# A change to a kernel

A Trainium2 kernel in Tile. Each change is traced through the code before it is run; then its result is given, and at the end why.

## The inputs

From the reference program:

~~~python
D_MODEL = 1024
BATCH = 1
SEQ = 256
DEPTH = 2
GLA_HEADS = 4
GLA_VW = D_MODEL // 2
GLA_DV = GLA_VW // GLA_HEADS
GLA_KW = GLA_VW // 2
GLA_DK = GLA_KW // GLA_HEADS
GLA_LORA = 16
GLA_TAU = 16.0
GLA_CHUNK = 64
RWKV_W = D_MODEL - GLA_VW
RWKV_HEAD = 64
RWKV_HEADS = RWKV_W // RWKV_HEAD
RWKV_W_LORA = 32
RWKV_A_LORA = 32
RWKV_G_LORA = 96
RWKV_LNX_EPS = 64e-5
ATT_HEADS = 8
ATT_HEAD = D_MODEL // ATT_HEADS
IDX_HEADS = 8
IDX_DIM = 64
TOPK_MAX = 256
Q_BLOCK = 128
ROPE_THETA = 10000.0
NEG = -1e30
PEER_HEADS = 8
PEER_DKEY = 128
PEER_NKEYS = 128
PEER_N_EXPERTS = PEER_NKEYS * PEER_NKEYS
PEER_TOPK = 16
PEER_TOKEN_BLOCK = 128
DN_ALPHA = (2 * DEPTH) ** 0.25
DN_BETA = (8 * DEPTH) ** -0.25
LN_EPS = 1e-5
N_EVEN = (DEPTH + 1) // 2
N_ODD = DEPTH // 2
GLA_SPLITS = (GLA_KW, GLA_KW, GLA_VW, GLA_VW, GLA_LORA)
RWKV_SPLITS = (RWKV_W, RWKV_W, RWKV_W, RWKV_W_LORA, RWKV_A_LORA, RWKV_G_LORA)
GLA_IN = sum(GLA_SPLITS)
RWKV_IN = sum(RWKV_SPLITS)
F32 = jnp.float32
def setup_inputs(seed: int = 0) -> dict:
    key = jax.random.key(seed)
    ks = iter(jax.random.split(key, 32))
    def nrm(shape, scale):
        return jax.random.normal(next(ks), shape, F32) * scale
    E, O, L, D = N_EVEN, N_ODD, DEPTH, D_MODEL
    return {
        'x': nrm((BATCH, SEQ, D), 1.0),
        'even_w_in': nrm((E, D, EVEN_IN), D ** -0.5),
        'gla_a_w2': nrm((E, GLA_LORA, GLA_KW), GLA_LORA ** -0.5),
        'gla_a_b': nrm((E, GLA_KW), 0.1),
        'gla_norm_g': 1.0 + nrm((E, GLA_DV), 0.05),
        'rwkv_mu': jax.random.uniform(next(ks), (E, RWKV_IN), F32, 0.0, 1.0),
        'rwkv_w0': jax.random.uniform(next(ks), (E, RWKV_W), F32, -6.5, -1.5),
        'rwkv_w2': nrm((E, RWKV_W_LORA, RWKV_W), 0.1 * RWKV_W_LORA ** -0.5),
        'rwkv_a0': nrm((E, RWKV_W), 0.1),
        'rwkv_a2': nrm((E, RWKV_A_LORA, RWKV_W), 0.5 * RWKV_A_LORA ** -0.5),
        'rwkv_g2': nrm((E, RWKV_G_LORA, RWKV_W), 2.0 * RWKV_G_LORA ** -0.5),
        'rwkv_k_k': 0.85 + nrm((E, RWKV_W), 0.05),
        'rwkv_k_a': 1.0 + nrm((E, RWKV_W), 0.05),
        'rwkv_r_k': nrm((E, RWKV_HEADS, RWKV_HEAD), 0.1),
        'rwkv_lnx_g': 1.0 + nrm((E, RWKV_W), 0.05),
        'rwkv_lnx_b': nrm((E, RWKV_W), 0.02),
        'even_w_out': nrm((E, D, D), DN_BETA * D ** -0.5),
        'odd_w_in': nrm((O, D, ODD_IN), D ** -0.5),
        'odd_w_out': nrm((O, D, D), DN_BETA * D ** -0.5),
        'mix_ln_g': 1.0 + nrm((L, D), 0.05),
        'mix_ln_b': nrm((L, D), 0.02),
        'peer_w_q': nrm((L, D, PEER_HEADS * PEER_DKEY), D ** -0.5),
        'peer_sub_keys': nrm((L, PEER_HEADS, 2, PEER_NKEYS, PEER_DKEY // 2), (PEER_DKEY // 2) ** -0.5),
        'peer_u': nrm((L, PEER_N_EXPERTS, D), D ** -0.5),
        'peer_v': nrm((L, PEER_N_EXPERTS, D), DN_BETA * PEER_HEADS ** -0.5),
        'ffn_ln_g': 1.0 + nrm((L, D), 0.05),
        'ffn_ln_b': nrm((L, D), 0.02),
    }
def setup_inputs(seed=0):
    import zlib
    import numpy as np
    out = dict(_drawn_inputs(seed))
    spreads = {}
    factors = {'gla_a_b': 4.795,
     'gla_norm_g': 4.148,
     'rwkv_w2': 8.0,
     'rwkv_a0': 3.375,
     'rwkv_k_k': 3.316,
     'rwkv_k_a': 2.895,
     'rwkv_lnx_g': 3.068,
     'rwkv_lnx_b': 5.055}
    for name, (base, spread) in spreads.items():
        noise = np.random.default_rng([zlib.crc32(name.encode()), seed]).standard_normal(out[name].shape)
        drawn = base * np.exp(spread * noise) if base else spread * noise
        out[name] = __import__('jax').numpy.asarray(drawn.astype(out[name].dtype))
    for name, factor in factors.items():
        out[name] = (out[name] * factor).astype(out[name].dtype)
    return out
~~~

## The kernel

This version passes the check below. Parts that the changes do not touch are left out, as marked.

~~~python
import math
from contextlib import ExitStack
import numpy as np
import concourse.bass as bass
import concourse.tile as tile
from concourse import mybir
from concourse._compat import with_exitstack
F32 = mybir.dt.float32
F32R = mybir.dt.float32r
U32 = mybir.dt.uint32
I32 = mybir.dt.int32
BF16 = mybir.dt.bfloat16
F16 = mybir.dt.float16
AF = mybir.ActivationFunctionType
OP = mybir.AluOpType
AX = mybir.AxisListType
PSUM = bass.MemoryType.PSUM
P = 128
T = 256
D = 1024
NE = 16384
HP = 8
SQ2 = math.sqrt(2.0)
KAPPA = math.exp(-0.5)
NEG = -1e30
MARK = -3e38
LN_EPS = 1e-5
LNX_EPS = 64e-5
CAND = ((0, 2, 16), (2, 2, 8), (4, 4, 4), (8, 8, 1))
NC = sum(na * nb for _, na, nb in CAND)
RATE = 1.65
GATE = 2.0 ** 15
TAIL = 8
HELD = 6
AHEAD = 84
CUT = 72
START = 50
PC = {}
def _cols():
    n = 0
    for name, w in (("w0", 4), ("a0", 4), ("kk", 4), ("ka", 4), ("rk", 4), ("lg", 4), ("lb", 4), ("mu", 14),
                    ("ab", 2), ("gn", 1)):
        PC[name] = n
        n += w
    return n
NPC = _cols()
MC = 1344 + T + 3 * P
DC = 4 * P + 6 * T
def ap(t, offset, dims):
    return bass.AP(tensor=t.tensor, offset=t.offset + offset, ap=dims)
class Core:
    def __init__(self, ctx, tc, a, stop):
        self.tc, self.nc, self.a, self.stop = tc, tc.nc, a, stop
        self.last = False
        pool = lambda name, bufs, **k: ctx.enter_context(tc.tile_pool(name=name, bufs=bufs, **k))
        self.const = pool("const", 1)
        self.raw = pool("raw", 3)
        self.hl = pool("hl", 3)
        self.xp = pool("xp", 1)
        self.small = pool("small", 2)
        self.acc_ps = pool("acc", 4, space=PSUM)
        self.w_ps = pool("wps", 4, space=PSUM)
        self.dram = pool("dram", 1, space=bass.MemoryType.DRAM)
    def load_raw(self, src):
        t = self.raw.tile([P, 1024], F32, name="raw")
        self.nc.sync.dma_start(t, src)
        return t
    def col_tile(self, w, i):
        return ap(w, i * P * 1024, [[1024, P], [1, 1024]])
    def row_tile(self, w, i):
        return ap(w, i * P * D, [[D, P], [1, D]])
    def split(self, src, h=None, l=None):
        raw = self.load_raw(src)
        if h is None:
            h = self.hl.tile([P, 1024], F32R, name="wh")
            l = self.hl.tile([P, 1024], F32R, name="wl")
        self.nc.scalar.copy(h, raw)
        self.nc.vector.tensor_sub(l, raw, h.bitcast(F32))
        return h, l
    def tiles(self, src, w, n):
        for i in range(n):
            yield self.split(src(w, i))
    def proj(self, out, h, l, xh, xl):
        mm = self.nc.tensor.matmul
        for k in range(8):
            s = slice(k * P, (k + 1) * P)
            mm(out, h[:, s], xh[:, k], start=k == 0, stop=False)
            mm(out, h[:, s], xl[:, k], start=False, stop=False)
            mm(out, l[:, s], xh[:, k], start=False, stop=k == 7)
    def accum(self, acc, ch, cl, vh, vl, first, last, tbs=(0, 1), dhs=(0, 1)):
        mm = self.nc.tensor.matmul
        for tb in tbs:
            c = slice(tb * P, (tb + 1) * P)
            for n, (x, y) in enumerate(((ch, vh), (ch, vl), (cl, vh))):
                for dh in dhs:
                    mm(acc[tb * 2 + dh], x[:, c], y[:, dh * 512:(dh + 1) * 512],
                       start=first and n == 0, stop=last and n == 2)
    def wps(self):
        return self.w_ps.tile([P, 512], F32, name="wps")
    def aps(self):
        return self.acc_ps.tile([P, 512], F32, name="acc")
    def accs(self):
        return [self.aps() for _ in range(4)]
    def consts(self):
        nc, a = self.nc, self.a
        c = self.const.tile([P, 3 * P + 16], F32, name="cst")
        nc.sync.dma_start(c, a["cst"])
        self.ident = c[:, 0:P]
        self.iota = self.const.tile([P, P, 4], F16, name="iota")
        nc.gpsimd.tensor_copy(self.iota, c[:, P:2 * P].unsqueeze(2).to_broadcast([P, P, 4]))
        self.ones = c[:, 2 * P:3 * P]
        self.iota16 = self.const.tile([P, 16, 16], BF16, name="iota16")
        nc.gpsimd.tensor_copy(self.iota16, c[:, 3 * P:3 * P + 16].unsqueeze(2).to_broadcast([P, 16, 16]))
        e = self.const.tile([P, 2], F32, name="eps")
        nc.vector.memset(e[:, 0:1], LN_EPS)
        nc.vector.memset(e[:, 1:2], LNX_EPS)
        self.eps = e
    def load_x(self):
        self.x = self.xp.tile([P, 2, D], F32, name="x")
        for tb in range(2):
            self.nc.sync.dma_start(self.x[:, tb], ap(self.a["x"], tb * P * D, [[D, P], [1, D]]))
            self.transpose_x(tb)
    def transpose_x(self, tb):
        nc = self.nc
        if tb == 0:
            self.xh = self.xp.tile([P, 8, T], F32R, name="xh")
            self.xl = self.xp.tile([P, 8, T], F32R, name="xl")
        for g in range(2):
            p = self.wps()
            for k in range(4):
                nc.tensor.transpose(p[:, k * P:(k + 1) * P],
                                    self.x[:, tb, (g * 4 + k) * P:(g * 4 + k + 1) * P], self.ident)
            o = (slice(None), slice(g * 4, g * 4 + 4), slice(tb * P, (tb + 1) * P))
            pv = p.rearrange("p (k t) -> p k t", k=4)
            nc.scalar.copy(self.xh[o], pv)
            nc.vector.tensor_sub(self.xl[o], pv, self.xh[o].bitcast(F32))
    def load_ln(self, row, dst):
        self.nc.sync.dma_start(dst, ap(self.a["ln"], row * 2 * D, [[0, P], [1, 2 * D]]))
        self.gb = dst
    def finish(self, acc, tb):
        V, S = self.nc.vector, self.nc.scalar
        x = self.x[:, tb]
        st = self.small.tile([P, 12], F32, name="st")
        ag = self.small.tile([P, 4], F32, name="ag")
        for dh in range(2):
            s = slice(dh * 512, (dh + 1) * 512)
            V.scalar_tensor_tensor(x[:, s], x[:, s], SQ2, acc[tb * 2 + dh], op0=OP.mult, op1=OP.add)
            V.bn_stats(st[:, dh * 6:dh * 6 + 6], x[:, s])
        V.bn_aggr(ag[:, 0:2], st)
        S.activation(ag[:, 2:3], ag[:, 1:2], AF.Sqrt, bias=self.eps[:, 0:1], scale=1.0)
        for dh in range(2):
            s = slice(dh * 512, (dh + 1) * 512)
            V.scalar_tensor_tensor(x[:, s], x[:, s], ag[:, 0:1], self.gb[:, s], op0=OP.subtract, op1=OP.mult)
            if dh == 0:
                V.reciprocal(ag[:, 3:4], ag[:, 2:3])
            V.scalar_tensor_tensor(x[:, s], x[:, s], ag[:, 3:4], self.gb[:, D:][:, s], op0=OP.mult, op1=OP.add)
            if self.last:
                self.nc.sync.dma_start(ap(self.out, tb * P * D + dh * 512, [[D, P], [1, 512]]), x[:, s])
        if not self.last:
            self.transpose_x(tb)
    def tail(self, acc, work, fresh):
        n = len(work)
        for tb in range(2):
            for dhs in ((0,), (1,)) if tb else ((0, 1),):
                for k, t in enumerate(work):
                    self.accum(acc, *t, fresh and k == 0, k == n - 1, (tb,), dhs)
            self.finish(acc, tb)
    def out_proj(self, layer, ct, held):
        acc = self.accs()
        w = self.a["wout"][layer]
        n = 8 - len(held)
        for k, (h, l) in enumerate(self.tiles(self.row_tile, w, n)):
            self.accum(acc, *ct[k], h, l, k == 0, False)
        self.tail(acc, [(*ct[k], *self.split(self.row_tile(w, k), *held[k - n])) for k in range(n, 8)], n == 0)
    def peer(self, layer):
        nc, a = self.nc, self.a
        V = nc.vector
        with ExitStack() as ctx:
            cp = ctx.enter_context(self.tc.tile_pool(name="cbuf", bufs=1))
            pk = ctx.enter_context(self.tc.tile_pool(name="pk", bufs=1))
            Ca, Cb = (cp.tile([P, n, T], F32, name=name) for name, n in (("Ca", CUT), ("Cb", P - CUT)))
            C = lambda i: Ca[:, i:i + 2] if i < CUT else Cb[:, i - CUT:i - CUT + 2]
            flat = [c.rearrange("p i t -> p (i t)") for c in (Ca, Cb)]
            space = [[0, START * T, CUT * T], [1, 0, (P - CUT) * T]]
            def scratch(n, dt=F32):
                w = n // 2 if dt == BF16 else n
                r = next(r for r in space if r[2] - r[1] >= w)
                s = flat[r[0]][:, r[1]:r[1] + w]
                r[1] += w
                return s if dt == F32 else s.bitcast(dt)
            skw = self.load_raw(ap(a["subk"], layer * P * 1024, [[1024, P], [1, 1024]]))
            sk = scratch(2048).rearrange("p (h c n) -> p h c n", h=8, c=2)
            nc.gpsimd.memset(sk, 0.0)
            for c in range(2):
                r = slice(c * 64, c * 64 + 64)
                nc.gpsimd.tensor_copy(sk[r, :, c], skw[r].rearrange("p (h n) -> p h n", h=8))
            qT = scratch(8 * T).rearrange("p (h t) -> p h t", h=8)
            wq = ap(a["wq"], layer * D * D, [[1, D * D]])
            for j, (h, l) in enumerate(self.tiles(self.col_tile, wq, 8)):
# ... lines 200 to 202 left out
                if j % 2:
                    nc.scalar.copy(qT[:, j - 1:j + 1].rearrange("p h t -> p (h t)"), p)
            picks = pk.tile([P, 4, T], F16, name="picks")
            state = {"k": 0, "m": 0}
            def background():
                for tb in range(2):
                    yield from self.route(tb, qT, sk, scratch, picks)
                for t4 in range(0, T, 4):
                    self.gates(pk, Ca, Cb, picks, t4, state["k"])
                    state["m"] = t4 + 4
                    yield 2.1
            work = background()
            budget = 0.0
            u = ap(a["u"], layer * NE * D, [[1, NE * D]])
            for i, (h, l) in enumerate(self.tiles(self.col_tile, u, P)):
# ... lines 218 to 220 left out
                if i % 2:
                    m = state["m"]
                    pv = p.rearrange("p (i t) -> p i t", i=2)
                    c = C(i - 1)
                    if m < T:
                        nc.scalar.activation(c[:, :, m:], pv[:, :, m:], AF.Gelu)
                    if m:
                        tmp = pk.tile([P, 2, T], F32, name="ge")
                        nc.scalar.activation(tmp[:, :, :m], pv[:, :, :m], AF.Gelu)
                        V.tensor_mul(c[:, :, :m], c[:, :, :m], tmp[:, :, :m])
                    state["k"] = i + 1
                budget += RATE
                while budget > 0 and work is not None:
                    n = next(work, None)
                    if n is None:
                        work = None
                    else:
                        budget -= n
            for _ in work or ():
                pass
            acc = self.accs()
            v = ap(a["v"], layer * NE * D, [[1, NE * D]])
            held, tail = [], []
            spare = None
            for i in range(P):
                if i >= P - TAIL:
                    h, l = held[i - P + TAIL]
                else:
                    h, l = self.split(self.row_tile(v, i))
                if i == AHEAD:
                    self.load_ln(2 * layer + 1, flat[1][:, 0:2 * D])
                    spare = cp.tile([P, CUT * T], F32R, name="spare", tag="Ca")
# ... lines 253 to 256 left out
                if i % 2 == 0:
                    if i < P - 4:
                        ch = pk.tile([P, 2, T], F32R, name="ch", tag="ohA", bufs=2)
                        cl = pk.tile([P, 2, T], F32R, name="cl", tag="ohB", bufs=2)
                    else:
                        ch, cl = (spare[:, o + n * 2 * T:o + (n + 1) * 2 * T].rearrange("p (i t) -> p i t", i=2)
                                  for n in range(2))
                        o += 4 * T
                    nc.scalar.copy(ch, C(i))
                    V.tensor_sub(cl, C(i), ch.bitcast(F32))
                if i < P - TAIL:
# ... lines 268 to 271 left out
    def gates(self, pk, Ca, Cb, picks, t4, k):
        nc = self.nc
        V = nc.vector
        p = self.aps()
        B = pk.tile([P, P, 4], F16, name="ohB", bufs=2)
        A = pk.tile([P, 2, P, 4], F16, name="ohA", bufs=2)
        bc = lambda n: picks[:, n, t4:t4 + 4].unsqueeze(1).to_broadcast([P, P, 4])
        V.tensor_tensor(B, self.iota, bc(1), op=OP.is_equal)
# ... lines 280 to 293 left out
    def route(self, tb, qT, sk, scratch, picks):
        nc = self.nc
        V = nc.vector
        ts = slice(tb * P, (tb + 1) * P)
# ... lines 298 to 341 left out
        V.tensor_scalar(q, pos, 8, None, op0=OP.bitwise_and)
        V.tensor_add(q, q, pos)
        V.tensor_scalar(m, pos, 32, None, op0=OP.is_ge)
        V.copy_predicated(fl, m, q)
        q, m = u(), u()
        V.tensor_scalar(q, pos, 12, None, op0=OP.bitwise_and)
        V.tensor_scalar(q, q, 3, 16, op0=OP.mult, op1=OP.add)
        V.tensor_add(q, q, pos)
        V.tensor_scalar(m, pos, 48, None, op0=OP.is_ge)
        V.copy_predicated(fl, m, q)
        q, m = u(), u()
        V.tensor_scalar(q, pos, 16, 896, op0=OP.mult, op1=OP.subtract)
        V.tensor_scalar(m, pos, 64, None, op0=OP.is_ge)
# ... lines 355 to 391 left out
    def even(self):
        nc, a = self.nc, self.a
        V, S, mm = nc.vector, nc.scalar, nc.tensor.matmul
# ... lines 395 to 397 left out
        with ExitStack() as ctx:
            mp = ctx.enter_context(self.tc.tile_pool(name="ev", bufs=1))
            tile = lambda name, *shape, **k: mp.tile([P, *shape], F32, name=name, **k)
# ... lines 401 to 415 left out
            self.bits = mp.tile([P, 3, P], I32, name="bits")
# ... lines 417 to 427 left out
            def project():
                h, l = first.pop(0) if first else next(stream)
                p = self.aps()
                self.proj(p[:, :T], h, l, self.xh, self.xl)
                return p
            def shifted(n, dst):
                for j in range(4 if n else 2):
                    i = j + (0, 2, 6, 10)[n]
                    p = project()
                    S.activation(dst[:, j], p[:, :T], AF.Copy, scale=omu[:, i:i + 1])
                    V.scalar_tensor_tensor(dst[:, j, 1:], p[:, :T - 1], col("mu", i), dst[:, j, 1:], op0=OP.mult,
                                           op1=OP.add)
# ... lines 440 to 494 left out
            def pairs(dst, src, w, bits):
                for c in range(2):
                    for n4 in range(0, 8, 4):
                        p = self.wps()
                        for n in range(4):
                            j, hh = divmod(n4 + n, 2)
                            mm(p[:, n * P:(n + 1) * P], src[:, 2 * j + c, hh], ar[:, 2 * j + c, w], start=True, stop=True)
                        V.tensor_tensor(dst[c][:, n4:n4 + 4].bitcast(U32), p.rearrange("p (n t) -> p n t", n=4).bitcast(U32),
                                        self.bits[:, bits].bitcast(U32).unsqueeze(1).to_broadcast([P, 4, P]),
                                        op=OP.bitwise_and)
# ... lines 505 to 549 left out
            rh, rl = (mp.tile([P, 4, T], F32R, name=n, tag=t) for n, t in (("rh", "v"), ("rl", "cs")))
            self.wkv(mp, (Lb, Rb, Lk, Rk), Tn, Tt, ar, vT, kT, bT, dsc, g, bon, rh, rl)
            gq, gk, gg = tile("gq", 2, T), tile("gk", 2, T), tile("gg", 4, T)
            GL = tile("GL", 1792, tag="lw")
# ... lines 554 to 565 left out
            def gate():
                for j in range(4):
                    S.copy(gg[:, j], project()[:, :T])
            ct = self.gla(mp, gq, gk, gvT, GL[:, 1024:].rearrange("p (j n e) -> p j n e", j=2, n=3), gate, gg, z, col)
            self.load_ln(0, tile("gb", 2 * D, tag="bh"))
            held = [tuple(mp.tile([P, D], F32R, name="held", tag=n) for n in t) for t in (
                ("ep", "gg"), ("Tn0", "Tn1"), ("Lk0", "Lk1"), ("k2", "lw"))]
            self.out_proj(0, [(rh[:, j], rl[:, j]) for j in range(4)] + ct, held)
    def inv_norm(self, r, sq, sums, sel, eps, scale=1.0):
        nc = self.nc
        V, S, mm = nc.vector, nc.scalar, nc.tensor.matmul
        N = sq.shape[-1]
# ... lines 578 to 583 left out
        else:
            S.activation(r, p[:, :N], AF.Sqrt, bias=eps, scale=scale)
        V.reciprocal(r, r)
        out = []
        per = 512 // N
        for j in range(4):
            if j % per == 0:
                out.append(self.wps())
            mm(out[-1][:, (j % per) * N:(j % per + 1) * N], sel[:, j], r, start=True, stop=True)
        return out
    def wkv(self, pp, L, Tn, Tt, ar, vT, kT, bT, dsc, g, bon, rh, rl):
        nc = self.nc
        V, S, mm = nc.vector, nc.scalar, nc.tensor.matmul
        f = lambda t: t.rearrange("p n t -> p (n t)")
        bc = lambda m, n: m.unsqueeze(1).to_broadcast([P, n, P])
        x4 = lambda name, *shape: pp.tile([P, *shape], F32, name=name, tag="x4", bufs=4)
        LbT, RbT, LkT, RkT = L
        groups = [(c, n4) for c in range(2) for n4 in (0, 4)]
        def product(l, r, c, n4):
            p = self.wps()
            for n in range(4):
                mm(p[:, n * P:(n + 1) * P], l(c, n4, n), r(c, n4, n), start=True, stop=True)
            return p
        lb, tn, tt = (lambda c, n4, n, t=t: t[c][:, n4 + n] for t in (LbT, Tn, Tt))
# ... lines 608 to 613 left out
        for c, n4 in groups:
            s4 = slice(n4, n4 + 4)
            p, q = product(tt, xx, c, n4), product(xx, tt, c, n4)
            V.tensor_add(f(Tn[c][:, s4]), f(Tn[c][:, s4]), p)
            V.tensor_add(f(Tt[c][:, s4]), f(Tt[c][:, s4]), q)
        for c, n4 in groups:
            p = product(lb, tn, c, n4)
            xs[c, n4] = x4("x", 4, P)
            S.copy(f(xs[c, n4]), p)
        for c, n4 in groups:
            s4 = slice(n4, n4 + 4)
            p, q = product(xx, tt, c, n4), self.wps()
            pv, qv = (t.rearrange("p (n t) -> p n t", n=n) for t, n in ((p, 4), (q, 8)))
            for n in range(4):
                mm(qv[0:64, n], Tt[c][:, n4 + n, 0:64], xs[c, n4][:, n, 0:64], start=True, stop=True)
            for b in range(0, P, 64):
                S.copy(Tt[c][b:b + 32, s4, b + 32:b + 64], pv[b:b + 32, :, b + 32:b + 64])
            V.tensor_copy(Tn[c][32:64, s4, 0:32], qv[32:64, 0:4, 0:32])
        for c in range(2):
            p = self.wps()
            pv = p.rearrange("p (n t) -> p n t", n=8)
            for n in range(8):
                mm(pv[64:, n], LbT[c][:, n, 64:], Tn[c][:, n, 0:64], start=True, stop=True)
            x = x4("x", 8, 64)
            nc.gpsimd.memset(x[0:64], 0.0)
            S.copy(x[64:], pv[64:])
            p = self.wps()
            pv = p.rearrange("p (n t) -> p n t", n=8)
            for n in range(8):
                mm(pv[0:64, n], x[:, n], Tt[c][:, n, 64:], start=True, stop=True)
            V.tensor_copy(Tt[c][0:64, :, 64:], pv[0:64])
        self.dump("Tt", Tt[0])
        S0 = pp.tile([P, 4, P], F32, name="S0", tag="ths")
        nc.gpsimd.memset(S0, 0.0)
        heads = [(j, hh, 2 * j + hh, slice(hh * 64, hh * 64 + 64), slice(j * P + hh * 64, j * P + hh * 64 + 64))
                 for j in range(4) for hh in range(2)]
        def columns(dst, left, right, more=()):
            for n4 in range(0, 8, 4):
                p = self.wps()
                for n in range(4):
                    j = (n4 + n) // 2
                    o = p[:, n * P:(n + 1) * P]
                    mm(o, left[:, n4 + n], right[:, j * P:(j + 1) * P], start=True, stop=not more)
                    for l, r in more:
                        mm(o, l(j), r(j), start=False, stop=True)
                for hh in range(2):
                    op = V.tensor_copy if hh else S.copy
                    op(dst.rearrange("p (j h i) -> p j h i", j=4, h=2)[:, n4 // 2:n4 // 2 + 2, hh],
                       p.rearrange("p (j h i) -> p j h i", j=2, h=2)[:, :, hh, hh * 64:hh * 64 + 64])
        for c in range(2):
            tc_ = slice(c * P, (c + 1) * P)
            rhs, sa = x4("rhs", 512), x4("sa", 512)
            columns(rhs, LkT[c], vT[:, c],
                    [(lambda j: ar[:, 2 * j + c, 0], lambda j: S0[:, j])] if c else ())
            columns(sa, Tt[c], rhs)
            if c == 0:
                p = self.wps()
                for j in range(4):
                    e = slice(j * P, (j + 1) * P)
                    mm(p[:, e], kT[:, e], vT[:, c, e], start=True, stop=False)
                    mm(p[:, e], bT[:, e], sa[:, e], start=False, stop=True)
                for hh in range(2):
                    h = slice(hh * 64, hh * 64 + 64)
                    V.tensor_mul(S0[h, :, h], p.rearrange("p (j i) -> p j i", j=4)[h, :, h],
                                 dsc[h].unsqueeze(2).to_broadcast([64, 4, 64]))
            p = self.wps()
            o = [p[:, j * P:(j + 1) * P] for j in range(4)]
            for j, hh, n, h, e in heads:
                mm(o[j][h], vT[:, c, e], RkT[c][:, n], start=j == 0, stop=False, skip_group_check=True)
            if c:
                for j in range(4):
                    mm(o[j], S0[:, j], ar[:, 2 * j + c, 1], start=False, stop=False, skip_group_check=True)
            for j, hh, n, h, e in heads:
                mm(o[j][h], sa[:, e], RbT[c][:, n], start=False, stop=j == 3, skip_group_check=True)
            yc = x4("yc", 4, P)
            S.copy(yc, p.rearrange("p (j t) -> p j t", j=4))
            sq = x4("sq", 4, P)
            S.activation(sq, yc, AF.Square)
            rs = self.inv_norm(pp.tile([P, P], F32, name="rn"), sq, self.bsum, self.bsel, self.eps[:, 1:2], 1.0 / 64)[0]
            V.tensor_mul(yc, yc, rs.rearrange("p (j t) -> p j t", j=4))
            V.tensor_mul(yc, yc, g[:, :, tc_])
            V.tensor_add(yc, yc, bon[:, :, tc_])
            S.copy(rh[:, :, tc_], yc)
            V.tensor_sub(rl[:, :, tc_], yc, rh[:, :, tc_].bitcast(F32))
            self.dump("y%d" % c, yc)
    def gla(self, mp, gq, gk, gvT, St, gate, gg, z, col):
        nc = self.nc
        V, S, mm = nc.vector, nc.scalar, nc.tensor.matmul
        fl = lambda t: t.rearrange("p j t -> p (j t)")
        G = mp.tile([P, 2048], F32, name="G", tag="kh")
        e, ki = (G[:, o:o + 2 * T].rearrange("p (j t) -> p j t", j=2) for o in (1024, 1536))
        V.scalar_tensor_tensor(fl(e), fl(z), -1.0, fl(z), op0=OP.mult, op1=OP.max)
        S.activation(fl(e), fl(e), AF.Exp, scale=-1.0)
        S.activation(fl(e), fl(e), AF.Ln, bias=self.ones[:, 0:1], scale=1.0)
        V.scalar_tensor_tensor(fl(z), fl(z), 0.0, fl(e), op0=OP.min, op1=OP.subtract)
        b = mp.tile([P, 2, 4, 64], F32, name="b", tag="wagl")
        bf = b.rearrange("p j n t -> p (j n t)")
        for j in range(2):
            V.tensor_tensor_scan(b[:, j].rearrange("p n t -> p (n t)"), self.reset[:, 0:T], z[:, j], 0.0,
                                 op0=OP.mult, op1=OP.add)
        qi = mp.tile([P, 2, 2, T], F32, name="qi", tag="ep")
        nc.gpsimd.memset(qi, 0.0)
        dec = mp.tile([P, 2, 4], F32, name="dec")
        v4 = lambda t: t.rearrange("p j (n t) -> p j n t", n=4)
        S.activation(fl(e), bf, AF.Exp, scale=1.0 / 16)
        for hh in range(2):
            h = slice(hh * 64, hh * 64 + 64)
            V.scalar_tensor_tensor(qi[h, :, hh], gq[h], 0.125, e[h], op0=OP.mult, op1=OP.mult)
        S.activation(fl(ki), bf, AF.Exp, scale=-1.0 / 16)
        V.tensor_mul(fl(ki), fl(ki), fl(gk))
        ko = e
        bl = b[:, :, :, 63]
        S.activation(dec, bl, AF.Exp, scale=1.0 / 16)
        for j in range(2):
            V.tensor_sub(v4(ko)[:, j], bl[:, j].unsqueeze(2).to_broadcast([P, 4, 64]), b[:, j])
        S.activation(fl(ko), fl(ko), AF.Exp, scale=1.0 / 16)
        V.tensor_mul(fl(ko), fl(ko), fl(gk))
        koT = mp.tile([P, 4, T], F32, name="koT", tag="k2")
        nc.gpsimd.memset(koT, 0.0)
        p = self.aps()
        for c in range(2):
            for j in range(2):
                nc.tensor.transpose(p[:, c * T + j * P:c * T + (j + 1) * P], ko[:, j, c * P:(c + 1) * P], self.ident)
        for hh in range(2):
            h = slice(hh * 64, hh * 64 + 64)
            S.copy(koT[h, hh::2], p.rearrange("p (c d) -> p c d", c=2)[h])
        AT = G[:, 0:1024].rearrange("p (n t) -> p n t", n=8)
        for c in range(2):
            p = self.aps()
            for j in range(2):
                mm(p[:, j * T:(j + 1) * T], ki[:, j, c * P:(c + 1) * P], qi[:, j, :, c * P:(c + 1) * P],
                   start=True, stop=True)
            V.tensor_tensor(AT[:, c * 4:c * 4 + 4].bitcast(U32), p.rearrange("p (n t) -> p n t", n=4).bitcast(U32),
                            self.bits[:, 2].bitcast(U32).unsqueeze(1).to_broadcast([P, 4, P]), op=OP.bitwise_and)
        for n in range(3):
            for j in range(2):
                p = self.aps()
                for hh in range(2):
                    h, hd = slice(hh * 64, hh * 64 + 64), 2 * j + hh
                    mm(p[h, :P], koT[:, n, hd * 64:(hd + 1) * 64], gvT[:, n // 2, hd * P:(hd + 1) * P],
                       start=True, stop=True)
                if n == 0:
                    S.copy(St[:, j, 0], p[:, :P])
                else:
                    V.scalar_tensor_tensor(St[:, j, n], St[:, j, n - 1], dec[:, j, n:n + 1], p[:, :P], op0=OP.mult,
                                           op1=OP.add)
        o = [ki, e]
        sq = G[:, 0:1024].rearrange("p (n t) -> p n t", n=4)
        for hd in range(4):
            j, hh = divmod(hd, 2)
            p = self.aps()
            for c in range(2):
                mm(p[:, c * P:(c + 1) * P], gvT[:, c, hd * P:(hd + 1) * P], AT[:, c * 4 + hd], start=c == 0,
                   stop=False, skip_group_check=True)
            for n in range(1, 4):
                mm(p[:, n * 64:(n + 1) * 64], St[:, j, n - 1], qi[:, j, hh, n * 64:(n + 1) * 64], start=False,
                   stop=n == 3, skip_group_check=True)
            S.copy(o[j][:, hh], p[:, :T])
        gate()
        cth = self.xp.tile([P, 8, T], F32R, name="xh")
        ctl = self.xp.tile([P, 8, T], F32R, name="xl")
        for j in range(2):
            S.activation(fl(sq[:, 2 * j:2 * j + 2]), fl(o[j]), AF.Square)
        rs = self.inv_norm(z[:, 0], sq, self.osum, self.osel, self.eps[:, 0:1], 1.0 / P)
        S.activation(fl(sq), fl(gg), AF.Tanh, scale=0.5)
        V.tensor_scalar(fl(sq), fl(sq), 0.5, 0.5, op0=OP.mult, op1=OP.add)
        V.tensor_mul(fl(sq), fl(sq), fl(gg))
        for j in range(2):
            js = slice(2 * j, 2 * j + 2)
            V.scalar_tensor_tensor(fl(o[j]), fl(o[j]), col("gn", 0), fl(sq[:, js]), op0=OP.mult, op1=OP.mult)
            V.tensor_mul(fl(o[j]), fl(o[j]), rs[j])
            S.copy(cth[:, js], o[j])
            V.tensor_sub(ctl[:, js], o[j], cth[:, js].bitcast(F32))
        return [(cth[:, j], ctl[:, j]) for j in range(4)]
    def dsa(self):
        nc, a = self.nc, self.a
        V, S, mm = nc.vector, nc.scalar, nc.tensor.matmul
        scale = 128 ** -0.5
        with ExitStack() as ctx:
            mp = ctx.enter_context(self.tc.tile_pool(name="ds", bufs=1))
            tmp = ctx.enter_context(self.tc.tile_pool(name="dst", bufs=2))
            dc = mp.tile([P, DC], F32, name="dcst")
            nc.sync.dma_start(dc, a["dcst"])
            perm = [dc[:, n * P:(n + 1) * P] for n in range(4)]
            o = 4 * P
            rope = [(dc[:, o + 2 * n * T:o + (2 * n + 1) * T], dc[:, o + (2 * n + 1) * T:o + (2 * n + 2) * T])
                    for n in range(2)]
            causf = [dc[:, o + (4 + n) * T:o + (5 + n) * T] for n in range(2)]
            causal = [t.bitcast(U32) for t in causf]
            wi = mp.tile([P, 2, 8], F32, name="wi")
            ki = mp.tile([P, T], F32, name="ki")
            kz = mp.tile([P, 2, T], F32, name="kz")
            nc.gpsimd.memset(kz, 0.0)
            qi = mp.tile([P, 4, T], F32, name="qi")
            k = mp.tile([P, T], F32, name="k")
            q = mp.tile([P, 8, T], F32, name="q")
            vn = mp.tile([P, 2, P], F32, name="vn")
            madd = mp.tile([P, 2, T], F32, name="madd")
            dest = [(ki, 1, 2)] + [(qi[:, j], 1, 1) for j in range(4)] + [(k, 0, 0), None] + \
                [(q[:, j], 0, 0) for j in range(8)]
            work = self.indexer(tmp, mp, qi, kz, wi, causal, causf, madd)
            for j, (h, l) in enumerate(self.tiles(self.col_tile, a["win1"], 15)):
                p = self.aps()
                self.proj(p[:, :T], h, l, self.xh, self.xl)
                x = tmp.tile([P, T], F32, name="x")
                S.copy(x, p[:, :T])
                if dest[j] is None:
                    p = self.wps()
                    for b in range(2):
                        nc.tensor.transpose(p[:, b * P:(b + 1) * P], x[:, b * P:(b + 1) * P], self.ident)
                    S.copy(vn.rearrange("p b d -> p (b d)"), p[:, :T])
                    continue
                d, w, n = dest[j]
                c, sn = rope[w]
                p = self.wps()
                mm(p[:, :T], perm[n], x, start=True, stop=True)
                y = tmp.tile([P, T], F32, name="y")
                V.tensor_mul(y, p[:, :T], sn)
                if j == 0:
                    p = self.wps()
                    mm(p[:, :T], perm[3], x, start=True, stop=True)
                    V.tensor_mul(d, p[:, :T], c)
                    for hh in range(2):
                        r = slice(hh * 64, hh * 64 + 64)
                        V.tensor_add(kz[r, hh], d[r], y[r])
                    p = self.wps()
                    for b in range(2):
                        nc.tensor.transpose(p[:, b * P:(b + 1) * P], x[:, b * P:(b + 1) * P], self.ident)
                    S.activation(wi, p[:, :T].rearrange("p (b c) -> p b c", b=2)[:, :, 64:72], AF.Copy,
                                 scale=8 ** -0.5 * 64 ** -0.5)
                else:
                    nc.gpsimd.tensor_mul(x, x, c)
                    V.tensor_add(d, x, y)
                if j >= 6:
                    for _ in range(6):
                        next(work, None)
            for _ in work:
                pass
            cth = mp.tile([P, 8, T], F32R, name="cth")
            ctl = mp.tile([P, 8, T], F32R, name="ctl")
            self.load_ln(2, mp.tile([P, 2 * D], F32, name="gb"))
            held = [mp.tile([P, 2 * D], F32R, name="held", tag="dcst" if n == HELD else f"held{n}") for n in range(HELD + 1)]
            held = [(t[:, 0:D], t[:, D:]) for t in held] + [(None, None)] * (7 - HELD)
            for tb in range(2):
                W = (tb + 1) * P
                ts = slice(tb * P, (tb + 1) * P)
                pr = mp.tile([P, 8, T], F32, name="pr", bufs=2)
                st = mp.tile([P, 3, 8], F32, name="st", bufs=2)
                for h in range(0, 8, 2):
                    p = self.wps()
                    pv = p.rearrange("p (h s) -> p h s", h=2)[:, :, :W]
                    for i in range(2):
                        mm(pv[:, i], q[:, h + i, ts], k[:, :W], start=True, stop=True)
                    V.scalar_tensor_tensor(pr[:, h:h + 2, :W], pv, scale,
                                           madd[:, tb, :W].unsqueeze(1).to_broadcast([P, 2, W]), op0=OP.mult, op1=OP.add)
                V.tensor_reduce(st[:, 0], pr[:, :, :W], axis=AX.X, op=OP.max, negate=True)
                for h in range(8):
                    S.activation(pr[:, h, :W], pr[:, h, :W], AF.Exp, bias=st[:, 0, h:h + 1], scale=1.0,
                                 accum_out=st[:, 1, h:h + 1])
                V.reciprocal(st[:, 2], st[:, 1])
                pT = mp.tile([P, 2, 8, P], F32, name="pT", bufs=2)
                for h in range(8):
                    V.tensor_scalar(pr[:, h, :W], pr[:, h, :W], st[:, 2, h:h + 1], None, op0=OP.mult)
                for sb in range(tb + 1):
                    for h4 in range(0, 8, 4):
                        p = self.wps()
                        for h in range(4):
                            nc.tensor.transpose(p[:, h * P:(h + 1) * P], pr[:, h4 + h, sb * P:(sb + 1) * P], self.ident)
                        S.copy(pT[:, sb, h4:h4 + 4].rearrange("p h t -> p (h t)"), p)
                for h4 in range(0, 8, 4):
                    p = self.wps()
                    for sb in range(tb + 1):
                        mm(p, vn[:, sb], pT[:, sb, h4:h4 + 4].rearrange("p h t -> p (h t)"), start=sb == 0, stop=sb == tb)
                    pv = p.rearrange("p (h t) -> p h t", h=4)
                    S.copy(cth[:, h4:h4 + 4, ts], pv)
                    V.tensor_sub(ctl[:, h4:h4 + 4, ts], pv, cth[:, h4:h4 + 4, ts].bitcast(F32))
            self.out_proj(1, [(cth[:, j], ctl[:, j]) for j in range(8)], held)
    def indexer(self, tmp, mp, qi, kz, wi, causal, causf, madd):
        nc = self.nc
        V, S, mm = nc.vector, nc.scalar, nc.tensor.matmul
        for tb in range(2):
            W = (tb + 1) * P
            ts = slice(tb * P, (tb + 1) * P)
            sc = mp.tile([P, T], F32, name="sc", bufs=2)
            for j in range(4):
                p = self.wps()
                pv = p.rearrange("p (h t) -> p h t", h=2)
                mm(pv[:, :, :W], qi[:, j, ts], kz[:, :, :W], start=True, stop=True)
                for hh in range(2):
                    rl = tmp.tile([P, T], F32, name="rl")
                    S.activation(rl[:, :W], pv[:, hh, :W], AF.Relu)
                    w = wi[:, tb, 2 * j + hh:2 * j + hh + 1]
                    if j + hh == 0:
                        V.tensor_scalar(sc[:, :W], rl[:, :W], w, None, op0=OP.mult)
                    else:
                        V.scalar_tensor_tensor(sc[:, :W], rl[:, :W], w, sc[:, :W], op0=OP.mult, op1=OP.add)
                    yield
            wk = mp.tile([P, T], F32, name="wk", bufs=2)
            m8 = mp.tile([P, 8], F32, name="m8", bufs=2)
            V.memset(wk[:, :W], NEG)
            V.copy_predicated(wk[:, :W], causal[tb][:, :W], sc[:, :W])
            for r in range(8):
                V.max(m8, wk[:, :W])
                V.match_replace(wk[:, :W], m8, wk[:, :W], MARK)
                yield
            V.tensor_scalar(wk[:, :W], wk[:, :W], MARK, None, op0=OP.is_equal)
            V.tensor_mul(wk[:, :W], wk[:, :W], causf[tb][:, :W])
            V.tensor_scalar(madd[:, tb, :W], wk[:, :W], -NEG, NEG, op0=OP.mult, op1=OP.add)
    def zero_scratch(self, pool):
        W = P * (P + 1)
        self.scr = [self.dram.tile([16, W], F32, name=f"scr{n}") for n in range(2)]
        z = pool.tile([P, W // 64], F32, name="zeros", tag="gg")
        self.nc.gpsimd.memset(z, 0.0)
        self.nc.sync.dma_start(ap(self.scr[1], 0, [[W // 8, P], [W // 64, 8], [1, W // 64]]),
                               z.unsqueeze(1).to_broadcast([P, 8, W // 64]))
    def blocks(self, pp, LbT, Tn, Tt):
        nc = self.nc
        V, S = nc.vector, nc.scalar
        B, W = 16, P * (P + 1)
        DU = pp.tile([P, 2, B * B], F32, name="DU", tag="ths")
        D, U = (DU[:, n].rearrange("p (m j) -> p m j", m=B) for n in range(2))
        R = pp.tile([P, B * B], F32, name="R", tag="x4", bufs=4)
# ... lines 936 to 942 left out
        for i in range(1, B):
            w = R[:, :i * i].rearrange("p (m j) -> p m j", m=i)
            V.tensor_mul(w, U[:, :i, :i], D[:, :i, i].unsqueeze(1).to_broadcast([P, i, i]))
            V.tensor_reduce(U[:, :i, i], w, axis=AX.X, op=OP.add)
        nc.sync.dma_start(diag(self.scr[1]), U)
        for c in range(2):
            nc.sync.dma_start(Tt[c], full(self.scr[1], c))
            for n4 in range(0, 8, 4):
                p = self.wps()
                for n in range(4):
                    nc.tensor.transpose(p[:, n * P:(n + 1) * P], Tt[c][:, n4 + n], self.ident)
                S.copy(Tn[c][:, n4:n4 + 4].rearrange("p n t -> p (n t)"), p)
    def dump(self, name, t):
        if self.stop and name in self.stop:
            self.nc.sync.dma_start(self.stop[name], t)
def layout(x, even_w_in, gla_a_w2, gla_a_b, gla_norm_g, rwkv_mu, rwkv_w0, rwkv_w2, rwkv_a0, rwkv_a2, rwkv_g2,
           rwkv_k_k, rwkv_k_a, rwkv_r_k, rwkv_lnx_g, rwkv_lnx_b, even_w_out, odd_w_in, odd_w_out, peer_w_q, peer_sub_keys, peer_u, peer_v, mix_ln_g, mix_ln_b, ffn_ln_g, ffn_ln_b):
    f = lambda t: np.ascontiguousarray(t)
    def cols(m):
        t = m.reshape(m.shape[:-2] + (8, P, m.shape[-1] // P, P))
        return f(np.moveaxis(t, (-2, -3, -4, -1), (-4, -3, -2, -1))).reshape(m.shape[:-2] + (-1, 1024))
# ... lines 964 to 970 left out
    gq, gk, gv, gg, gal, r, k, v, wl, al, gl = np.split(
        w, np.cumsum([256, 256, 512, 512, 16, 512, 512, 512, 32, 32]), axis=1)
    z = lambda n: np.zeros((D, n), np.float32)
    win0 = np.concatenate([wl, al, z(64), gl, gal, z(16), k, r, v, gq, gk, gv, gg], 1)
# ... lines 975 to 997 left out
    for n, mask in enumerate((i < j, i <= j, (i <= j) & (i // 64 == j // 64))):
        mcst[:, 1344 + T + n * P:1344 + T + (n + 1) * P] = mask
    q, k, v, qi, ki, wi = np.split(odd_w_in[0], np.cumsum([1024, 128, 128, 512, 64]), axis=1)
    win1 = np.concatenate([ki, wi, z(56), qi, k, v, q], 1)
    dcst = np.zeros((P, DC), np.float32)
# ... lines 1003 to 1006 left out
    for n, dim in ((0, 128), (1, 64)):
# ... lines 1008 to 1012 left out
        dcst[:, o:o + T] = np.tile(c, (P // half, 1))
        dcst[:, o + T:o + 2 * T] = np.tile(np.concatenate([-sn, sn], 0), (P // dim, 1))
    for tb in range(2):
# ... lines 1016 to 1026 left out
def tile_kernel(ctx: ExitStack, tc: tile.TileContext, a, out: bass.AP):
    c = Core(ctx, tc, a, None)
    c.out = out
    c.consts()
    c.load_x()
    for layer in range(2):
        (c.dsa if layer else c.even)()
        c.last = layer == 1
        c.peer(layer)
def kernel(**inputs):
    import concourse.bacc as bacc
    from concourse.bass_utils import run_bass_kernel_spmd
    nc = bacc.Bacc("TRN2", target_bir_lowering=False, num_devices=1)
    arrays = layout(**{n: np.asarray(t) for n, t in inputs.items()})
    a = {n: nc.dram_tensor(n, t.shape, mybir.dt.from_np(t.dtype), kind="ExternalInput").ap()
         for n, t in arrays.items()}
    out = nc.dram_tensor("out", (T, D), F32, kind="ExternalOutput").ap()
    with tile.TileContext(nc) as tc:
        tile_kernel(tc, a, out)
    r = run_bass_kernel_spmd(nc, [arrays], core_ids=[0])
    return r.results[0]["out"].reshape(1, T, D)
~~~

## The check

Each version is built for the chip and then run in the instruction-level simulator with its race detector on. The run must end, and the outputs must be finite and agree with the reference within bounds. A version can fail by a data race, a semaphore race, a deadlock, NaN or inf, wrong values, a read of memory that it has not written, or a refusal by the build. The simulator fills memory that was never written with NaN and refuses most reads of bytes that still belong to an earlier tile. Tile gives a tile its slot at its first write; tiles of one tag take their slots in the order in which the code first writes them, while other ready work may be reordered; a deadlock over slots is found when the kernel is built.

## Change 1, to the kernel above

~~~diff
--- before.py
+++ after.py
@@ -32,6 +32,8 @@
 GATE = 2.0 ** 15
 TAIL = 8
 HELD = 6
+STEPS = 6
+PAIRS = {12: (0,), 13: (2,), 14: (4, 6)}
 AHEAD = 84
 CUT = 72
 START = 50
@@ -812,6 +814,41 @@
             dest = [(ki, 1, 2)] + [(qi[:, j], 1, 1) for j in range(4)] + [(k, 0, 0), None] + \
                 [(q[:, j], 0, 0) for j in range(8)]
             work = self.indexer(tmp, mp, qi, kz, wi, causal, causf, madd)
+            cth = mp.tile([P, 8, T], F32R, name="cth")
+            ctl = mp.tile([P, 8, T], F32R, name="ctl")
+            def attend(h):
+                for tb in range(2):
+                    W = (tb + 1) * P
+                    ts = slice(tb * P, W)
+                    pr = mp.tile([P, 2, W], F32, name=f"pr{tb}", bufs=2)
+                    st = mp.tile([P, 3, 2], F32, name=f"st{tb}", bufs=2)
+                    p = self.wps()
+                    pv = p.rearrange("p (h s) -> p h s", h=2)[:, :, :W]
+                    for i in range(2):
+                        mm(pv[:, i], q[:, h + i, ts], k[:, :W], start=True, stop=True)
+                    V.scalar_tensor_tensor(pr, pv, scale, madd[:, tb, :W].unsqueeze(1).to_broadcast([P, 2, W]),
+                                           op0=OP.mult, op1=OP.add)
+                    self.late = V.tensor_reduce(st[:, 0], pr, axis=AX.X, op=OP.max, negate=True)
+                    for i in range(2):
+                        S.activation(pr[:, i], pr[:, i], AF.Exp, bias=st[:, 0, i:i + 1], scale=1.0,
+                                     accum_out=st[:, 1, i:i + 1])
+                    V.reciprocal(st[:, 2], st[:, 1])
+                    for i in range(2):
+                        S.activation(pr[:, i], pr[:, i], AF.Copy, scale=st[:, 2, i:i + 1])
+                    p = self.wps()
+                    pv = p.rearrange("p (s h t) -> p s h t", s=2, h=2)[:, :tb + 1]
+                    for sb in range(tb + 1):
+                        for i in range(2):
+                            nc.tensor.transpose(pv[:, sb, i], pr[:, i, sb * P:(sb + 1) * P], self.ident)
+                    pT = mp.tile([P, tb + 1, 2, P], F32, name=f"pT{tb}", bufs=2)
+                    S.copy(pT, pv)
+                    p = self.wps()
+                    pv = p[:, :T]
+                    for sb in range(tb + 1):
+                        mm(pv, vn[:, sb], pT[:, sb].rearrange("p h t -> p (h t)"), start=sb == 0, stop=sb == tb)
+                    pv = pv.rearrange("p (h t) -> p h t", h=2)
+                    S.copy(cth[:, h:h + 2, ts], pv)
+                    V.tensor_sub(ctl[:, h:h + 2, ts], pv, cth[:, h:h + 2, ts].bitcast(F32))
             for j, (h, l) in enumerate(self.tiles(self.col_tile, a["win1"], 15)):
                 p = self.aps()
                 self.proj(p[:, :T], h, l, self.xh, self.xl)
@@ -844,49 +881,13 @@
                 else:
                     nc.gpsimd.tensor_mul(x, x, c)
                     V.tensor_add(d, x, y)
-                if j >= 6:
-                    for _ in range(6):
-                        next(work, None)
-            for _ in work:
-                pass
-            cth = mp.tile([P, 8, T], F32R, name="cth")
-            ctl = mp.tile([P, 8, T], F32R, name="ctl")
+                for _ in range(STEPS if 4 <= j < min(PAIRS) else 0 if j < 4 else 99):
+                    next(work, None)
+                for h in PAIRS.get(j, ()):
+                    attend(h)
             self.load_ln(2, mp.tile([P, 2 * D], F32, name="gb"))
             held = [mp.tile([P, 2 * D], F32R, name="held", tag="dcst" if n == HELD else f"held{n}") for n in range(HELD + 1)]
             held = [(t[:, 0:D], t[:, D:]) for t in held] + [(None, None)] * (7 - HELD)
-            for tb in range(2):
-                W = (tb + 1) * P
-                ts = slice(tb * P, (tb + 1) * P)
-                pr = mp.tile([P, 8, T], F32, name="pr", bufs=2)
-                st = mp.tile([P, 3, 8], F32, name="st", bufs=2)
-                for h in range(0, 8, 2):
-                    p = self.wps()
-                    pv = p.rearrange("p (h s) -> p h s", h=2)[:, :, :W]
-                    for i in range(2):
-                        mm(pv[:, i], q[:, h + i, ts], k[:, :W], start=True, stop=True)
-                    V.scalar_tensor_tensor(pr[:, h:h + 2, :W], pv, scale,
-                                           madd[:, tb, :W].unsqueeze(1).to_broadcast([P, 2, W]), op0=OP.mult, op1=OP.add)
-                V.tensor_reduce(st[:, 0], pr[:, :, :W], axis=AX.X, op=OP.max, negate=True)
-                for h in range(8):
-                    S.activation(pr[:, h, :W], pr[:, h, :W], AF.Exp, bias=st[:, 0, h:h + 1], scale=1.0,
-                                 accum_out=st[:, 1, h:h + 1])
-                V.reciprocal(st[:, 2], st[:, 1])
-                pT = mp.tile([P, 2, 8, P], F32, name="pT", bufs=2)
-                for h in range(8):
-                    V.tensor_scalar(pr[:, h, :W], pr[:, h, :W], st[:, 2, h:h + 1], None, op0=OP.mult)
-                for sb in range(tb + 1):
-                    for h4 in range(0, 8, 4):
-                        p = self.wps()
-                        for h in range(4):
-                            nc.tensor.transpose(p[:, h * P:(h + 1) * P], pr[:, h4 + h, sb * P:(sb + 1) * P], self.ident)
-                        S.copy(pT[:, sb, h4:h4 + 4].rearrange("p h t -> p (h t)"), p)
-                for h4 in range(0, 8, 4):
-                    p = self.wps()
-                    for sb in range(tb + 1):
-                        mm(p, vn[:, sb], pT[:, sb, h4:h4 + 4].rearrange("p h t -> p (h t)"), start=sb == 0, stop=sb == tb)
-                    pv = p.rearrange("p (h t) -> p h t", h=4)
-                    S.copy(cth[:, h4:h4 + 4, ts], pv)
-                    V.tensor_sub(ctl[:, h4:h4 + 4, ts], pv, cth[:, h4:h4 + 4, ts].bitcast(F32))
             self.out_proj(1, [(cth[:, j], ctl[:, j]) for j in range(8)], held)
     def indexer(self, tmp, mp, qi, kz, wi, causal, causf, madd):
         nc = self.nc
~~~

### Trace

1. Hunks, in order.
 - H1 adds the host constants `STEPS = 6` and `PAIRS = {12: (0,), 13: (2,), 14: (4, 6)}`.
 - H2 creates `cth`, `ctl` (pool `ds`) before the projection loop and defines `attend(h)`. It uses tags `pr0`, `pr1`, `st0`, `st1`, `pT0`, `pT1` (bufs 2), three `wps` tiles per `tb`, and `self.late`. Normalisation moves to ScalarE.
 - H3 changes when `work` is stepped, calls `attend`, and deletes the final `for _ in work`, the later `cth`/`ctl` and the old two-block attention with tags `pr`, `st`, `pT`.

2. Names. `PAIRS.get(j, ())` with `for h in ...` rebinds `h`, which was the weight tile. By then `self.proj(p[:, :T], h, l, ...)` of that trip has been emitted, and the next trip unpacks a new `(h, l)`. Inside `attend`, `h` is the parameter, and `q`, `k`, `vn`, `madd`, `scale` come from the closure. Does the loop rebind any of these? It assigns none of the five. `self.late` has no printed reader. Closed.

3. When is each head ready? `dest` holds index 0 `ki`, 1 to 4 `qi[:, 0..3]`, 5 `k`, 6 `None`, and 7 to 14 `q[:, 0..7]`.
 - j=12 writes `q[:, 5]`; `attend(0)` reads heads 0 and 1, written at j=7 and 8.
 - j=13: `attend(2)` reads heads 2 and 3, from j=9 and 10.
 - j=14: `V.tensor_add(d, x, y)` writes `q[:, 7]`, then `attend(4)` reads 4 and 5 (j=11, 12) and `attend(6)` reads 6 and 7 (j=13, 14).
 `k` comes from j=5 and `vn` from j=6, both before j=12. Every read is of bytes written earlier in program order.

4. Is the indexer started too soon? Its first call is now at j=4, after `qi[:, 3]` is written by `V.tensor_add(d, x, y)`. It reads `qi[:, j, ts]` for j 0 to 3, `kz` (memset plus the j=0 adds), `wi` (j=0) and the causal parts of `dc` (DMA at the top). All are written earlier. It starts exactly on the first trip where all of `qi` exists.

5. Is `madd` finished before j=12? Each `tb` yields 8 times for scores and 8 times in the top-k loop, so 32 yields, and a 33rd `next` runs the last `V.tensor_scalar(madd[:, 1, ...])`. The j=6 trip takes `continue`, so no steps there. Steps: j=4 gives 6, j=5 12, j=7 18, j=8 24, j=9 30, j=10 36. The generator therefore ends during j=10, and its tail has run. `next(work, None)` on the exhausted generator is harmless, and the `99` for j≥12 is a guard. The deleted drain loop had nothing left to do.

6. Does an indexer PSUM tile stay open across other `wps` users? Its `p` lives over two yields (hh=0, hh=1). The count at each pause is 6, 12, 18, 24, 30. 6 is even within the scores; 12 is in the top-k of tb=0; 18 is two steps into tb=1 (16+2), even; 24 is at the end of scores. The last reader of each `p` (hh=1) has been emitted at each pause. With four slots no cycle arises.

7. Slots in `attend`. Per `tb`, `wps` is taken for scores (read by `V.scalar_tensor_tensor`), for transposes (read by `S.copy(pT, pv)`), and for the output (read by `S.copy(cth...)` and `V.tensor_sub(ctl...)`). Each tile's last reader is emitted before the next is first written. Per call each of `pr0`, `pr1`, `st0`, `st1`, `pT0`, `pT1` has one tile; the third call (h=4) reuses the slot of h=0, whose readers are all emitted. No reader of an old tile depends on a newer one. No deadlock found.

8. Shapes, tb=0. W=128 and `ts` is 0..128. `pr` is [P,2,128]; `pv` is [P,2,128] strided by 256 in the bank; the broadcast `madd` is [P,2,128]. `st[:, 0]` is [P,2] against the reduce of [P,2,128] along X. The transpose view `"p (s h t)"` with s=2, h=2 gives t=128 over 512 columns; `[:, :1]` is [P,1,2,128], equal to `pT`. tb=1: W=256, `ts = slice(128, 256)`, `pr` [P,2,256], `pT` [P,2,2,128], four transposes filling 512 columns, one 2 KiB bank. Unwritten columns of the tb=0 tiles are never read, since `pv` is cut to `:tb + 1` or `:W`.

9. PSUM accumulation. The two score matmuls share a bank, each with `start=True, stop=True`. The PSUM page of the Trainium skill says such a start clears the written bits of the bank and not its data, so head i=0's scores survive i=1's start. In the output, `start=sb == 0, stop=sb == tb` is a single group over `p[:, :T]`: tb=0 has one matmul, tb=1 two, the second adding on set bits. No other group opens in that bank.

10. Arithmetic. `vn[:, sb]` is [s, d] as lhsT and `pT[:, sb]` is [s, (h t)], so the product is [d, (h t)], viewed as `"p (h t)"` with h=2 and stored in `cth[:, h:h + 2, ts]`. The maximum is per head and row, negated, and feeds the Exp bias; `accum_out` gives the row sum; `V.reciprocal(st[:, 2], st[:, 1])` comes next.

11. Is `S.activation(pr[:, i], pr[:, i], AF.Copy, scale=st[:, 2, i:i + 1])` legal? The ScalarE page gives ACTIVATE a [128,1] pointer scale. It is in place with identical access patterns. The stale-operand hazard for a ScalarE `scale` needs an unsynchronised producer; here VectorE writes `st[:, 2]`, and Tile tracks that read-after-write with a semaphore. Copy computes scale·x, the same as the old `V.tensor_scalar` multiply. Its table availability is covered, since that page lists copy as a filler in every set.

12. Other operands. `V.scalar_tensor_tensor` has one PSUM input (`pv`) with `madd` in SBUF; `V.tensor_sub` has PSUM `pv` and SBUF `cth`. The one-PSUM-input limit is kept. GpSimd touches no PSUM in the change. All new operands start at partition 0.

13. Coverage and last use. `PAIRS` gives h = 0, 2, 4, 6, each for both `tb`, so all 8 heads × 256 tokens of `cth` and `ctl` are written before `out_proj(1, ...)` reads them. Held tile n=6 has tag `dcst`, 2*D floats against DC = 512 + 1536 = 2048, equal size. The last readers of `dc` are the j=14 rope lines, emitted before the held writes; `attend` reads `madd`, not `dc`. No stale read there.

14. Space. Removed: `pr` 2×8192, `pT` 2×8192 and `st` 2×96 bytes per partition. Added: `pr0` 2×1024, `pr1` 2×2048, `pT0` 2×1024, `pT1` 2×2048 and small `st`s, about 12 KiB. The pool shrinks by about 20 KiB; `cth` and `ctl` keep their size.

15. Weighing. No fault was found. The riskiest new access is the read of `madd[:, tb, :W]` at j=12 after the drain loop was removed; it closes with the 36 steps emitted by j=10 against the 33 needed. Next is `q[:, 7]` at j=14, closed by `V.tensor_add(d, x, y)` standing before `attend(6)`. The left-out parts of peer are not touched. The forecast is a pass.

Verdict before the run: it passes the check (chance of passing: 93 in 100).

### Result

The version passed the check.

## Why change 1 passed

A near version read memory that it had not written, or went out of bounds:

~~~text
RuntimeError: Attempt to read data for sbuf tensor madd_10533 (id: 1300) accessed memory that's potentially conflicting with
  - spare_9604 (line 254, id: 1132)
~~~

From that version to this one:

~~~diff
--- before.py
+++ after.py
@@ -33,5 +33,5 @@
 TAIL = 8
 HELD = 6
-STEPS = 4
+STEPS = 6
 PAIRS = {12: (0,), 13: (2,), 14: (4, 6)}
 AHEAD = 84
@@ -882,7 +882,6 @@
                     nc.gpsimd.tensor_mul(x, x, c)
                     V.tensor_add(d, x, y)
-                if j >= 4:
-                    for _ in range(STEPS):
-                        next(work, None)
+                for _ in range(STEPS if 4 <= j < min(PAIRS) else 0 if j < 4 else 99):
+                    next(work, None)
                 for h in PAIRS.get(j, ()):
                     attend(h)
~~~

The weakest place is the mask. `attend(0)` reads `madd[:, tb, :W]` at j=12, and the drain `for _ in work` is gone. Each `tb` of `indexer` yields 8 + 8 times, 32 in all. The write of `madd[:, 1, :W]` stands after the last yield, so it needs a 33rd `next`.

The line `for _ in range(STEPS if 4 <= j < min(PAIRS) else 0 if j < 4 else 99)` with `STEPS = 6` steps at j=4, 5, 7, 8, 9, 10 and 11 (j=6 takes `continue`). The total is 36 at j=10, so the generator has already ended there. The `99` at j=12 is a guard that would drain any steps left before the first `attend`.

The near version took 4 steps per trip from j=4. At j=12 it had made 8 × 4 = 32 calls, one too few. `attend(0)` at tb=1 therefore read `madd[:, 1]` before the code wrote it. The message names `madd` as read, in bytes that had belonged to `spare`, a tile of the first `peer`. The message gives no index, but the 17th call had already written `madd[:, 0, :W]`, so the part not yet written that `attend(0)` reads is `madd[:, 1]`.

The deciding rule is that dependencies follow program order: a read emitted before its write in program order gets no dependency on it.

On a chip. No chip run of this version is shown, and a pass in the simulator leaves that open.

The trace in hindsight. Step 5 decided it: 32 yields, a 33rd `next` for the last `madd` write, and 36 calls by j=10. The near version's 32 calls at j=12 show that this count is the real margin. Step 14's sums hold: 32,768 bytes of `pr` and `pT` removed, 12,288 added. Step 13's 2048 for `DC` holds too. The result settles, for the simulator, the doubts on slots (steps 6 and 7) and on the `dcst` reuse (step 13). No step rested on left-out lines.

To carry over. When a consumer moves into a loop that steps a generator and the final drain is removed, count the `next` calls made before the first read. Add one beyond the yields if the last write follows the last yield, and skip trips that `continue`.
